# Release of the expert output row buffers to ScalarE, and the bounds on the loaded pass count

A Trainium2 kernel in raw Bass, reviewed for correctness before it was run.

## The reference

~~~python
import math
import jax, jax.numpy as jnp
from jax import lax
import numpy as np
D_MODEL = 1024
BATCH = 1
SEQ = 512
DEPTH = 2
CHUNK = 64
Q_BLOCK = 128
EPS = 1e-6
ROPE_THETA = 10000.0
CONV_DIM = D_MODEL
CONV_W = 3
SSD_HEADS = 16
SSD_HEAD_DIM = 64
SSD_DIM = SSD_HEADS * SSD_HEAD_DIM
SSD_GROUPS = 2
SSD_STATE = 64
SSD_CONV_W = 4
SSD_CONV_DIM = SSD_DIM + 2 * SSD_GROUPS * SSD_STATE
IN_EVEN = 3 * CONV_DIM + SSD_DIM + SSD_CONV_DIM + SSD_HEADS
MIX_EVEN = CONV_DIM + SSD_DIM
DIFF_HEADS = 8
DIFF_HEAD_DIM = 64
D_FF = 2816
N_EXPERTS = 8
TOP_K = 2
MOE_BLOCK = 128
N_EVEN = (DEPTH + 1) // 2
N_ODD = DEPTH // 2
kernel_name = "hybrid_conv_ssd_diffattn_moe_trunk"
def rmsnorm(x, g):
    xf = x.astype(jnp.float32)
    xf = xf * lax.rsqrt(jnp.mean(xf * xf, axis=-1, keepdims=True) + EPS)
    return (xf * g.astype(jnp.float32)).astype(x.dtype)
def causal_dwconv(x, w):
    k, c = w.shape
    return lax.conv_general_dilated(
        x, w.astype(x.dtype)[:, None, :], window_strides=(1,), padding=[(k - 1, 0)],
        dimension_numbers=("NWC", "WIO", "NWC"), feature_group_count=c)
def swiglu(x, w_gate, w_up, w_down):
    return (jax.nn.silu(x @ w_gate) * (x @ w_up)) @ w_down
def ssd_scan(x, dt, a, bm, cm):
    b, s, g, r, p = x.shape
    n = bm.shape[-1]
    nc = s // CHUNK
    x = x.reshape(b, nc, CHUNK, g, r, p)
    dt = dt.reshape(b, nc, CHUNK, g, r)
    bm = bm.reshape(b, nc, CHUNK, g, n)
    cm = cm.reshape(b, nc, CHUNK, g, n)
    xdt = x * dt[..., None]
    a_cs = jnp.cumsum(jnp.moveaxis(dt * a, 2, -1), axis=-1)
    idx = jnp.arange(CHUNK)
    tri = idx[:, None] >= idx[None, :]
    seg = a_cs[..., :, None] - a_cs[..., None, :]
    decay = jnp.exp(jnp.where(tri, seg, -jnp.inf))
    cb = jnp.einsum("bclgn,bcsgn->bcgls", cm, bm)
    y_diag = jnp.einsum("bcgrls,bcsgrp->bclgrp", cb[:, :, :, None] * decay, xdt)
    decay_states = jnp.exp(a_cs[..., -1:] - a_cs)
    xw = xdt * jnp.moveaxis(decay_states, -1, 2)[..., None]
    states = jnp.einsum("bclgn,bclgrp->bcgrpn", bm, xw)
    chunk_decay = jnp.exp(a_cs[..., -1])
    def step(h, inp):
        st, dec = inp
        return h * dec[..., None, None] + st, h
    h0 = jnp.zeros((b, g, r, p, n), x.dtype)
    _, prev = lax.scan(step, h0, (jnp.moveaxis(states, 1, 0), jnp.moveaxis(chunk_decay, 1, 0)))
    prev = jnp.moveaxis(prev, 0, 1)
    y_off = jnp.einsum("bclgn,bcgrpn->bclgrp", cm, prev) * jnp.moveaxis(jnp.exp(a_cs), -1, 2)[..., None]
    return (y_diag + y_off).reshape(b, s, g, r, p)
def conv_ssd_mixer(h, w_in, conv_w, ssd_conv_w, ssd_conv_b, dt_bias, a_log, d_skip, ssd_norm_g, w_out):
    b, s, _ = h.shape
    proj = h @ w_in
    cuts = np.cumsum([CONV_DIM, CONV_DIM, CONV_DIM, SSD_DIM, SSD_CONV_DIM]).tolist()
    bg, cg, hv, z, xbc, dt_raw = jnp.split(proj, cuts, axis=-1)
    y_a = bg * causal_dwconv(cg * hv, conv_w)
    xbc = jax.nn.silu(causal_dwconv(xbc, ssd_conv_w) + ssd_conv_b.astype(xbc.dtype))
    xs, bm, cm = jnp.split(xbc, [SSD_DIM, SSD_DIM + SSD_GROUPS * SSD_STATE], axis=-1)
    r = SSD_HEADS // SSD_GROUPS
    f32 = jnp.float32
    dt = jax.nn.softplus(dt_raw.astype(f32) + dt_bias.astype(f32))
    a = -jnp.exp(a_log.astype(f32))
    xs5 = xs.astype(f32).reshape(b, s, SSD_GROUPS, r, SSD_HEAD_DIM)
    y = ssd_scan(xs5, dt.reshape(b, s, SSD_GROUPS, r), a.reshape(SSD_GROUPS, r),
                 bm.astype(f32).reshape(b, s, SSD_GROUPS, SSD_STATE),
                 cm.astype(f32).reshape(b, s, SSD_GROUPS, SSD_STATE))
    y = y + d_skip.astype(f32).reshape(SSD_GROUPS, r)[:, :, None] * xs5
    y = y.reshape(b, s, SSD_DIM) * jax.nn.silu(z.astype(f32))
    yg = y.reshape(b, s, SSD_GROUPS, SSD_DIM // SSD_GROUPS)
    yg = yg * lax.rsqrt(jnp.mean(yg * yg, axis=-1, keepdims=True) + EPS)
    y_b = (yg.reshape(b, s, SSD_DIM) * ssd_norm_g.astype(f32)).astype(h.dtype)
    return jnp.concatenate([y_a, y_b], axis=-1) @ w_out
def rope_tables(seq):
    inv = 1.0 / (ROPE_THETA ** (jnp.arange(0, DIFF_HEAD_DIM, 2, dtype=jnp.float32) / DIFF_HEAD_DIM))
    ang = jnp.arange(seq, dtype=jnp.float32)[:, None] * inv[None, :]
    return jnp.cos(ang), jnp.sin(ang)
def apply_rope(x, cos, sin):
    xf = x.astype(jnp.float32)
    half = xf.shape[-1] // 2
    x1, x2 = xf[..., :half], xf[..., half:]
    c, s_ = cos[None, :, None, :], sin[None, :, None, :]
    return jnp.concatenate([x1 * c - x2 * s_, x2 * c + x1 * s_], axis=-1).astype(x.dtype)
def diff_attention(h, w_qkv, q_norm, k_norm, lam_q1, lam_k1, lam_q2, lam_k2, sub_norm, w_o, lambda_init, cos, sin):
    b, s, _ = h.shape
    q, k, v = jnp.split(h @ w_qkv, 3, axis=-1)
    q = apply_rope(rmsnorm(q.reshape(b, s, 2 * DIFF_HEADS, DIFF_HEAD_DIM), q_norm), cos, sin)
    k = apply_rope(rmsnorm(k.reshape(b, s, 2 * DIFF_HEADS, DIFF_HEAD_DIM), k_norm), cos, sin)
    v = v.reshape(b, s, DIFF_HEADS, 2 * DIFF_HEAD_DIM)
    q = jnp.transpose(q, (0, 2, 1, 3))
    k = jnp.transpose(k, (0, 2, 1, 3))
    v = jnp.transpose(v, (0, 2, 1, 3))
    f32 = jnp.float32
    lam = (jnp.exp(jnp.sum(lam_q1.astype(f32) * lam_k1.astype(f32)))
           - jnp.exp(jnp.sum(lam_q2.astype(f32) * lam_k2.astype(f32))) + lambda_init)
    scale = 1.0 / math.sqrt(DIFF_HEAD_DIM)
    outs = []
    for q0 in range(0, s, Q_BLOCK):
        q1 = q0 + Q_BLOCK
        qb, kb, vb = q[:, :, q0:q1], k[:, :, :q1], v[:, :, :q1]
        sc = jnp.einsum("bhqd,bhkd->bhqk", qb, kb).astype(f32) * scale
        qpos = jnp.arange(q0, q1)
        kpos = jnp.arange(q1)
        mask = (kpos[None, :] // CHUNK) <= (qpos[:, None] // CHUNK)
        p = jax.nn.softmax(jnp.where(mask, sc, -jnp.inf), axis=-1)
        p = p.reshape(b, DIFF_HEADS, 2, Q_BLOCK, q1)
        a = p[:, :, 0] - lam * p[:, :, 1]
        outs.append(jnp.einsum("bhqk,bhkd->bhqd", a.astype(v.dtype), vb))
    o = jnp.concatenate(outs, axis=2)
    o = rmsnorm(o, sub_norm) * (1.0 - lambda_init)
    o = jnp.transpose(o, (0, 2, 1, 3)).reshape(b, s, DIFF_HEADS * 2 * DIFF_HEAD_DIM)
    return o @ w_o
def moe_swiglu(h, w_router, w_gate_e, w_up_e, w_down_e):
    b, s, d = h.shape
    t = b * s
    xf = h.reshape(t, d)
    logits = (xf @ w_router).astype(jnp.float32)
    top_logit, top_idx = lax.top_k(logits, TOP_K)
    gates = jax.nn.softmax(top_logit, axis=-1)
    flat_e = top_idx.reshape(-1)
    flat_tok = jnp.repeat(jnp.arange(t, dtype=jnp.int32), TOP_K)
    flat_g = gates.reshape(-1)
    order = jnp.argsort(flat_e)
    se, st, sg = flat_e[order], flat_tok[order], flat_g[order]
    counts = jnp.bincount(flat_e, length=N_EXPERTS)
    starts = jnp.cumsum(counts) - counts
    padded = (counts + MOE_BLOCK - 1) // MOE_BLOCK * MOE_BLOCK
    pends = jnp.cumsum(padded)
    pstarts = pends - padded
    n_assign = t * TOP_K
    dest = pstarts[se] + (jnp.arange(n_assign) - starts[se])
    cap = n_assign + N_EXPERTS * MOE_BLOCK
    n_blocks = cap // MOE_BLOCK
    slot_tok = jnp.full((cap,), t, jnp.int32).at[dest].set(st)
    slot_gate = jnp.zeros((cap,), jnp.float32).at[dest].set(sg)
    block_e = jnp.minimum(jnp.searchsorted(pends, jnp.arange(n_blocks) * MOE_BLOCK, side="right"), N_EXPERTS - 1)
    xpad = jnp.concatenate([xf, jnp.zeros((1, d), xf.dtype)], axis=0)
    xb = xpad[slot_tok].reshape(n_blocks, MOE_BLOCK, d)
    def expert_block(args):
        xblk, e = args
        return swiglu(xblk, w_gate_e[e], w_up_e[e], w_down_e[e])
    yb = lax.map(expert_block, (xb, block_e)).reshape(cap, d)
    out = jnp.zeros((t + 1, d), jnp.float32).at[slot_tok].add(yb.astype(jnp.float32) * slot_gate[:, None])
    return out[:t].astype(h.dtype).reshape(b, s, d)
def setup_inputs(seed: int = 0) -> dict:
    key = jax.random.key(seed)
    ks = iter(jax.random.split(key, 48))
    f32 = jnp.float32
    def normal(shape, scale):
        return jax.random.normal(next(ks), shape, f32) * scale
    def gain(shape):
        return 1.0 + normal(shape, 0.02)
    D, F, E = D_MODEL, D_FF, N_EXPERTS
    dt0 = jnp.exp(jax.random.uniform(next(ks), (N_EVEN, SSD_HEADS), f32) * (math.log(0.1) - math.log(0.001)) + math.log(0.001))
    inp = {
        "x": normal((BATCH, SEQ, D), 1.0),
        "even_norm_mix": gain((N_EVEN, D)),
        "even_w_in": normal((N_EVEN, D, IN_EVEN), D ** -0.5),
        "even_conv_w": normal((N_EVEN, CONV_W, CONV_DIM), CONV_W ** -0.5),
        "ssd_conv_w": normal((N_EVEN, SSD_CONV_W, SSD_CONV_DIM), SSD_CONV_W ** -0.5),
        "ssd_conv_b": normal((N_EVEN, SSD_CONV_DIM), 0.02),
        "ssd_dt_bias": dt0 + jnp.log(-jnp.expm1(-dt0)),
        "ssd_a_log": jnp.log(jax.random.uniform(next(ks), (N_EVEN, SSD_HEADS), f32, 1.0, 16.0)),
        "ssd_d": gain((N_EVEN, SSD_HEADS)),
        "ssd_norm_g": gain((N_EVEN, SSD_DIM)),
        "even_w_out": normal((N_EVEN, MIX_EVEN, D), MIX_EVEN ** -0.5),
        "even_norm_ffn": gain((N_EVEN, D)),
        "ffn_w_gate": normal((N_EVEN, D, F), D ** -0.5),
        "ffn_w_up": normal((N_EVEN, D, F), D ** -0.5),
        "ffn_w_down": normal((N_EVEN, F, D), F ** -0.5),
        "odd_norm_mix": gain((N_ODD, D)),
        "attn_w_qkv": normal((N_ODD, D, 3 * D), D ** -0.5),
        "attn_q_norm": gain((N_ODD, DIFF_HEAD_DIM)),
        "attn_k_norm": gain((N_ODD, DIFF_HEAD_DIM)),
        "attn_lambda_q1": normal((N_ODD, DIFF_HEAD_DIM), 0.1),
        "attn_lambda_k1": normal((N_ODD, DIFF_HEAD_DIM), 0.1),
        "attn_lambda_q2": normal((N_ODD, DIFF_HEAD_DIM), 0.1),
        "attn_lambda_k2": normal((N_ODD, DIFF_HEAD_DIM), 0.1),
        "attn_sub_norm": gain((N_ODD, 2 * DIFF_HEAD_DIM)),
        "attn_w_o": normal((N_ODD, D, D), D ** -0.5),
        "odd_norm_ffn": gain((N_ODD, D)),
        "moe_w_router": normal((N_ODD, D, E), D ** -0.5),
        "moe_w_gate": normal((N_ODD, E, D, F), D ** -0.5),
        "moe_w_up": normal((N_ODD, E, D, F), D ** -0.5),
        "moe_w_down": normal((N_ODD, E, F, D), F ** -0.5),
    }
    return inp
def reference(x, even_norm_mix, even_w_in, even_conv_w, ssd_conv_w, ssd_conv_b, ssd_dt_bias, ssd_a_log,
              ssd_d, ssd_norm_g, even_w_out, even_norm_ffn, ffn_w_gate, ffn_w_up, ffn_w_down,
              odd_norm_mix, attn_w_qkv, attn_q_norm, attn_k_norm, attn_lambda_q1, attn_lambda_k1,
              attn_lambda_q2, attn_lambda_k2, attn_sub_norm, attn_w_o, odd_norm_ffn,
              moe_w_router, moe_w_gate, moe_w_up, moe_w_down):
    cos, sin = rope_tables(x.shape[1])
    for layer in range(DEPTH):
        i = layer // 2
        if layer % 2 == 0:
            h = rmsnorm(x, even_norm_mix[i])
            x = x + conv_ssd_mixer(h, even_w_in[i], even_conv_w[i], ssd_conv_w[i], ssd_conv_b[i],
                                   ssd_dt_bias[i], ssd_a_log[i], ssd_d[i], ssd_norm_g[i], even_w_out[i])
            h = rmsnorm(x, even_norm_ffn[i])
            x = x + swiglu(h, ffn_w_gate[i], ffn_w_up[i], ffn_w_down[i])
        else:
            lambda_init = 0.8 - 0.6 * math.exp(-0.3 * layer)
            h = rmsnorm(x, odd_norm_mix[i])
            x = x + diff_attention(h, attn_w_qkv[i], attn_q_norm[i], attn_k_norm[i], attn_lambda_q1[i],
                                   attn_lambda_k1[i], attn_lambda_q2[i], attn_lambda_k2[i], attn_sub_norm[i],
                                   attn_w_o[i], lambda_init, cos, sin)
            h = rmsnorm(x, odd_norm_ffn[i])
            x = x + moe_swiglu(h, moe_w_router[i], moe_w_gate[i], moe_w_up[i], moe_w_down[i])
    return x
_drawn_inputs = setup_inputs
def setup_inputs(seed=0):
    import zlib
    import numpy as np
    out = dict(_drawn_inputs(seed))
    spreads = {}
    factors = {'ssd_norm_g': 2.799,
     'even_norm_ffn': 2.736,
     'attn_q_norm': 3.157,
     'attn_k_norm': 4.298,
     'attn_lambda_q1': 3.038,
     'attn_lambda_k1': 3.929,
     'attn_lambda_k2': 3.842,
     'attn_sub_norm': 21.672,
     'odd_norm_ffn': 8.0}
    for name, (base, spread) in spreads.items():
        noise = np.random.default_rng([zlib.crc32(name.encode()), seed]).standard_normal(out[name].shape)
        drawn = base * np.exp(spread * noise) if base else spread * noise
        out[name] = __import__('jax').numpy.asarray(drawn.astype(out[name].dtype))
    for name, factor in factors.items():
        out[name] = (out[name] * factor).astype(out[name].dtype)
    return out
~~~

## The kernel before

This version passed the check below.

Parts that the change does not touch are left out, as marked.

~~~python
import math
import numpy as np
import concourse.bass as bass
from concourse import mybir
F32 = mybir.dt.float32
F32R = mybir.dt.float32r
I32 = mybir.dt.int32
U32 = mybir.dt.uint32
ALU = mybir.AluOpType
ACT = mybir.ActivationFunctionType
AX = mybir.AxisListType
P = 128
D = 1024
SEQ = 512
NT = SEQ // P
KD = D // P
EPS = 1e-6
SSD_HEADS, SSD_HD, SSD_N = 16, 64, 64
GROUP_HEADS = SSD_HEADS // 2
XBC_TILES = (D + 4 * SSD_N) // P
COL_CG, COL_HV, COL_Z, COL_XBC = D, 2 * D, 3 * D, 4 * D
COL_END = 4 * D + XBC_TILES * P + SSD_HEADS
HEADS, HD = 16, 64
PAIRS = HEADS // 2
SCALE = 1.0 / math.sqrt(HD)
LAMBDA_INIT = 0.8 - 0.6 * math.exp(-0.3)
NEG = -1e30
FF = 2816
FT = FF // P
HALF_FT = FT // 2
HALF_UNITS = (HALF_FT + 1) // 2
E = 8
CAP = 160
MAXPASS = (2 * SEQ + E * (CAP - 1)) // CAP
ROUNDS = FT // 2
WSLOTS = 4
RAW_SLOTS = 4
HL_SLOTS = 4
AHEAD = 3
UNIT = KD * P
U_XBC = 0
U_DT = U_XBC + XBC_TILES
U_Z = U_DT + 1
U_A = U_Z + 8
U_OUT = U_A + 3 * KD
U_FF = U_OUT + 16
FF_HALF = 2 * HALF_FT + 2 * HALF_UNITS
U_QKV = U_FF + 2 * FF_HALF
U_WO = U_QKV + 24
N_UNITS = U_WO + 8
G_Z, G_OUT, G_DOWN, G_QKV, G_WO = 0, 2, 4, 8, 14
R_CONV, R_SCONV, R_SBIAS = 0, 3 * KD, 3 * KD + 4 * XBC_TILES
N_ROWS = R_SBIAS + XBC_TILES
def build_trunk(nc, t, y_dram):
    base = (nc.sbuf_base + 63) // 64 * 64
    top = nc.sbuf_usable_end
    def place(name, shape, dtype, offset):
        n = int(np.prod(shape[1:])) * 4
        assert base + offset + n <= top, (name, base + offset + n - top)
        return nc.alloc_sbuf_tensor_at(name, shape, dtype, offset=base + offset), offset + n
    K4 = 4096
    x_sb, o = place("x_sb", [P, NT, D], F32, 0)
    act_a_hi, o = place("act_a_hi", [P, KD, SEQ], F32R, o)
    act_a_lo, o_b = place("act_a_lo", [P, KD, SEQ], F32R, o)
    act_b_hi, o = place("act_b_hi", [P, KD, SEQ], F32R, o_b)
    act_b_lo, o = place("act_b_lo", [P, KD, SEQ], F32R, o)
    raw, o = place("raw", [P, RAW_SLOTS, UNIT], F32, o)
    w_hi, o = place("w_hi", [P, HL_SLOTS, UNIT], F32R, o)
# ... lines 69 to 78 left out
    scratch = o
    xbcT, o = place("xbcT", [P, XBC_TILES, SEQ], F32, scratch)
    zs, o = place("zs", [P, NT, D], F32, o)
    xs, o = place("xs", [P, D], F32, o)
# ... lines 83 to 92 left out
    conv_in, o = place("conv_in", [P, 520], F32, o_conv)
    conv_acc, cg_sb = htmp[:, 0:SEQ], htmp[:, SEQ:2 * SEQ]
    o_xs = scratch + XBC_TILES * SEQ * 4 + NT * D * 4
    xbc_in, o2 = place("xbc_in", [P, 2, 516], F32, o_xs)
    xbc_acc, o2 = place("xbc_acc", [P, 2, SEQ], F32, o2)
    dt_rows, o2 = place("dt_rows", [P, SEQ], F32, o2)
    rows_sb, o2 = place("rows_sb", [P, P], F32, o2)
    ff_hi, o = place("ff_hi", [P, HALF_FT, SEQ], F32R, scratch)
    ff_lo, o = place("ff_lo", [P, HALF_FT, SEQ], F32R, o)
    ff_gate, o = place("ff_gate", [P, 2, SEQ], F32, o)
    ff_val, o = place("ff_val", [P, 2, SEQ], F32, o)
    q_tok, o = place("q_tok", [P, NT, D], F32, scratch)
    k_tok, o = place("k_tok", [P, NT, D], F32, o)
# ... lines 106 to 110 left out
    head_ss, o = place("head_ss", [P, 64], F32, o)
    rot_tmp, o = place("rot_tmp", [P, SEQ], F32, o_b)
    rot_sum, o = place("rot_sum", [P, SEQ], F32, o)
    sq_tmp, o = place("sq_tmp", [P, SEQ], F32, o)
    qT, o = place("qT", [P, KD, SEQ], F32, SEQ * NT * 4 * 2)
    kT, o = place("kT", [P, KD, SEQ], F32, o)
    probs, o = place("probs", [P, 2, 2, SEQ], F32, scratch)
    diff, o = place("diff", [P, 2, SEQ], F32, o)
    diffT, o = place("diffT", [P, 2, SEQ], F32, o)
    soft, o3 = place("soft", [P, 2, 8], F32, scratch + 64 * 1024 // 1)
    o_tok, o = place("o_tok", [P, NT, D], F32, scratch + NT * D * 4)
    ps = nc.alloc_psum_tensor("ps", [P, 8, 512], F32)
    def flat(ap):
        return ap.bitcast(F32)
    sems = {}
    def sem(name):
        sems[name] = nc.alloc_semaphore(name)
        return sems[name]
    unit_in = [sem(f"unit_in{i}") for i in range(RAW_SLOTS)]
    hi_done, lo_done, unit_used = sem("hi_done"), sem("lo_done"), sem("unit_used")
# ... lines 131 to 159 left out
    def feature_unit(w, c):
        return w[:, c:c + P].rearrange("(k p) n -> p k n", p=P), (KD, P)
    def token_unit(w, k0, c, n=2):
        return w[k0 * P:(k0 + n) * P, c:c + 512].rearrange("(k p) n -> p k n", p=P), (n, 512)
    w_in, w_out = t["even_w_in"][0], t["even_w_out"][0]
    w_gate, w_up, w_down = t["ffn_w_gate"][0], t["ffn_w_up"][0], t["ffn_w_down"][0]
# ... lines 166 to 179 left out
    def size(u):
        return units[u][1][0] * units[u][1][1]
    gains = [t["even_norm_mix"], t["ssd_norm_g"], t["even_norm_ffn"], t["odd_norm_mix"]]
    block = nc.Block()
# ... lines 184 to 228 left out
    def _(pe):
# ... lines 230 to 254 left out
        def of(hi, lo, k0=0):
            return lambda k, tt: (hi[:, k - k0, tt * P:(tt + 1) * P], lo[:, k - k0, tt * P:(tt + 1) * P])
        def turn(n, source, first_bank):
            for tt in range(NT):
# ... lines 259 to 352 left out
        def mixed(k, tt):
            return of(act_b_hi, act_b_lo)(k, tt) if k < KD else of(act_a_hi, act_a_lo, KD)(k, tt)
        token_out(G_OUT, U_OUT, 2 * KD, mixed)
        token_out(G_OUT + 1, U_OUT + 8, 2 * KD, mixed)
# ... lines 357 to 395 left out
        N = len(items)
# ... lines 397 to 434 left out
    def _(act):
# ... lines 436 to 578 left out
        N = len(items)
# ... lines 580 to 606 left out
    def _(pool):
# ... lines 608 to 625 left out
        def heads(ap, lo, n):
            return ap[:, lo:lo + n].unsqueeze(2).to_broadcast([P, n, SSD_HD])
        def ssd_first(c):
            d = dts[:, 1, c * 16:c * 16 + 16]
# ... lines 630 to 672 left out
    def _(dve):
# ... lines 674 to 694 left out
        def col(r):
            return cols[:, r:r + 1]
        def add_to_x(g, last_unit, c0):
            dve.wait_ge(unit_used, last_unit + 1)
# ... lines 699 to 762 left out
        def ssd_second(c):
            def grouped(ap):
                return ap.rearrange("p (h d) -> p h d", h=GROUP_HEADS)
            def spread(rows, lo):
                return es[rows, lo:lo + 8].unsqueeze(2).to_broadcast([rows.stop - rows.start, 8, SSD_HD])
            every = slice(0, P)
            dve.wait_ge(ssd_out, c + 1)
# ... lines 770 to 875 left out
                dve.drain()
                dve.tensor_tensor(tot, tot, tmp, ALU.add)
                dve.wait_ge(qk_root, n + 1)
                dve.reciprocal(head_ss[:, 16:24], head_ss[:, 8:16])
                dve.drain()
                dve.tensor_tensor(dst[:, tt, 512 * (g % 2):512 * (g % 2) + 512].rearrange("p (h d) -> p h d", h=8),
                                  tot, head_ss[:, 16:24].unsqueeze(2).to_broadcast([P, 8, HD]),
                                  ALU.mult).then_inc(qk_ready, 1)
                dve.drain()
        items = [(pair, i) for pair in range(PAIRS) for i in range(NT)]
        N = len(items)
        dve.wait_ge(qk_turned, 16)
        for n in range(N + 2):
            if n < N:
                pair, i = items[n]
                w = P * (i + 1)
                s2 = soft[:, n % 2, :]
                dve.wait_ge(scores_done, n + 1)
                for m in range(2):
                    dve.reduce_max(s2[:, 4 + m:5 + m], ps[:, 2 * (n % 2) + m, 0:w], AX.X)
                dve.drain()
                dve.tensor_scalar(s2[:, 0:2], s2[:, 4:6], -SCALE, None, ALU.mult).then_inc(bias_ready, 1)
            if 1 <= n <= N:
                pair, i = items[n - 1]
                w = P * (i + 1)
                b = (n - 1) % 2
                s2 = soft[:, b, :]
                dve.wait_ge(exp_done, 2 * n)
                dve.reciprocal(s2[:, 4:6], s2[:, 2:4])
                dve.drain()
                dve.tensor_scalar(s2[:, 5:6], s2[:, 5:6], stat[:, 61:62], None, ALU.mult)
                if n >= 3:
                    dve.wait_ge(diff_turned, n - 2)
                dve.tensor_scalar(diff[:, b, 0:w], probs[:, b, 0, 0:w], s2[:, 4:5], None, ALU.mult)
                dve.drain()
                dve.scalar_tensor_tensor(diff[:, b, 0:w], probs[:, b, 1, 0:w], s2[:, 5:6], diff[:, b, 0:w],
                                         ALU.mult, ALU.add).then_inc(diff_ready, 1)
            if n >= 2:
                pair, i = items[n - 2]
                dve.wait_ge(heads_out, n - 1)
                dve.tensor_copy(o_tok[:, i, pair * P:(pair + 1) * P], ps[:, 6 + n % 2, 0:P]).then_inc(heads_evac, 1)
        for tt in range(NT):
            dve.drain()
            dve.tensor_tensor(htmp[:], o_tok[:, tt, :], o_tok[:, tt, :], ALU.mult)
            dve.drain()
            dve.reduce_sum(head_ss[:, 8 * tt:8 * tt + 8], htmp[:].rearrange("p (h d) -> p h d", h=8), AX.X)
        dve.drain().then_inc(o_sq, 1)
        dve.wait_ge(o_rms, 1)
        dve.reciprocal(head_ss[:, 32:64], head_ss[:, 32:64])
        dve.tensor_scalar(att_small[:, 6 * HD:8 * HD], att_small[:, 6 * HD:8 * HD], 1.0 - LAMBDA_INIT, None, ALU.mult)
        dve.drain()
        for tt in range(NT):
            v = o_tok[:, tt, :].rearrange("p (h d) -> p h d", h=8)
            dve.tensor_tensor(v, v, head_ss[:, 32 + 8 * tt:40 + 8 * tt].unsqueeze(2).to_broadcast([P, 8, P]), ALU.mult)
            dve.drain()
            dve.tensor_tensor(v, v, att_small[:, 6 * HD:8 * HD].unsqueeze(1).to_broadcast([P, 8, P]),
                              ALU.mult).then_inc(h_ready, 1)
            if tt >= 1:
                turned_low(4, tt - 1, act_b_hi, act_b_lo)
        turned_low(4, NT - 1, act_b_hi, act_b_lo)
        for g in range(2):
            add_to_x(G_WO + g, U_WO + 4 * g + 3, 512 * g)
    block.__exit__(None, None, None)
    return dict(x_sb=x_sb, sem=sem, place=place, ps=ps, acc_evac=acc_evac)
def build_experts(nc, t, out, place, sem, x_sb, ps, y_dram):
    slot_tok = nc.dram_tensor("slot_tok", ((MAXPASS + 1) * CAP, 1), I32, kind="Internal").ap()
    h_dram = nc.dram_tensor("h_rows", (SEQ, D), F32, kind="Internal").ap()
    CAP2 = CAP - P
    w_gate, o = place("w_gate", [P, WSLOTS, KD, 2 * P], F32, NT * D * 4)
    w_up, o = place("w_up", [P, WSLOTS, KD, 2 * P], F32, o)
    w_down, o_ring = place("w_down", [P, WSLOTS, 2, D], F32, o)
    y_got, _ = place("y_got", [P, 2 * NT, D], F32, NT * D * 4)
    xT, o = place("xT", [P, KD, CAP], F32, o_ring)
    xT_next, o = place("xT_next", [P, KD, CAP], F32, o)
    hid, o = place("hid", [P, FT, CAP], F32, o)
    silu_g, o = place("silu_g", [P, 2, CAP], F32, o)
    yT, o = place("yT", [P, KD, CAP], F32, o)
    x_rows, o = place("x_rows", [P, D], F32, o)
    x_rows2, o = place("x_rows2", [P, D], F32, o)
    y_rows, o = place("y_rows_sb", [P, D], F32, o)
    y_rows2, o = place("y_rows2_sb", [P, D], F32, o)
    hT, _ = place("hT", [P, KD, SEQ], F32, o_ring)
    h_tok, o = place("h_tok", [P, 2, D], F32, o)
    gain, o = place("gain_moe", [P, D], F32, o)
    w_router, o = place("w_router", [P, KD, E], F32, o)
    ident, o = place("ident_moe", [P, P], F32, o)
    ones, o = place("ones_moe", [P, P], F32, o)
    t_lt, o = place("t_lt", [P, P], F32, o)
    rt, o = place("rt", [P, 512], F32, o)
    idx, o = place("idx", [P, 32], I32, o)
    top_i, o = place("top_i", [P, NT, 8], U32, o)
    def cut(lo, n):
        return rt[:, lo:lo + n]
    stat, logits, tops = cut(0, 16), cut(16, 32), cut(48, 32)
    chosen, onehot = cut(80, 8), cut(96, 64)
    sel, rank, cnt = cut(160, 32), cut(192, 32), cut(224, 8)
    nb, end, first = cut(232, 8), cut(240, 8), cut(248, 8)
    slot_f, gate, iota_e, iota_w, pass_f = cut(256, 8), cut(264, 8), cut(272, 8), cut(280, 16), cut(296, 16)
    work, gdiff, eps = cut(320, 64), cut(384, 12), cut(400, 1)
    ones8 = cut(408, 8)
    slot_i, slot_y, tok_i, npass_i, pass_i = idx[:, 0:8], idx[:, 8:16], idx[:, 16:20], idx[:, 20:21], None
    idx_a, idx_b = idx[:, 21:22], idx[:, 22:23]
    pass_t, o = place("pass_t", [P, 16], I32, o)
    zero_i, o = place("zero_i", [P, 32], I32, o)
    moe_in, set_up, rms, h_made, h_sent = (sem("moe_in"), sem("set_up"), sem("moe_rms"), sem("h_made"),
                                           [sem("h_sent0"), sem("h_sent1")])
    h_turned, hT_made, routed = sem("h_turned"), sem("hT_made"), sem("routed")
    gate_diff, gate_exp, sel_made, ranked = sem("gate_diff"), sem("gate_exp"), sem("sel_made"), sem("ranked")
    slots_made, passes_made, table_zero, scattered = (sem("slots_made"), sem("passes_made"),
                                                      sem("table_zero"), sem("scattered"))
    idx_in, rows_got = sem("idx_in"), sem("rows_got")
    x_turned, x_copied, xT_made = sem("x_turned"), sem("x_copied"), sem("xT_made")
    w_in = [sem(f"w_in{s}") for s in range(WSLOTS)]
    tile_done, silu_done, hid_made = sem("tile_done"), sem("silu_done"), sem("hid_made")
    down_done, acc_read = sem("down_done"), sem("acc_read")
    y_turned, y_copied, y_stored = sem("y_turned"), sem("y_copied"), sem("y_stored")
    pool_step = sem("pool_step")
    y_back = [sem(f"y_back{i}") for i in range(2 * NT)]
    out_made, out_stored = sem("out_made"), sem("out_stored")
    def uses(s):
        return (ROUNDS - s + WSLOTS - 1) // WSLOTS
    def last_use(s):
        return s + WSLOTS * (uses(s) - 1)
    def n_passes(eng):
        return eng.value_load(npass_i[0:1, :], min_val=0, max_val=MAXPASS)
    block = nc.Block()
    block.__enter__()
    @block.sync
    def _(sp):
        sp.dma_start(gain[:], t["odd_norm_ffn"][0].partition_broadcast(P)).then_inc(moe_in, 16)
        sp.dma_start(w_router[:], t["moe_w_router"][0].rearrange("(k p) e -> p k e", p=P)).then_inc(moe_in, 16)
        for tt in range(NT):
            sp.wait_ge(h_made, tt + 1)
            sp.dma_start(h_dram[tt * P:(tt + 1) * P, :], h_tok[:, tt % 2, :]).then_inc(h_sent[tt % 2], 16)
        sp.wait_ge(passes_made, 1)
        n = n_passes(sp)
        with sp.Fori(0, MAXPASS) as w:
            with sp.If(w < n):
                e = sp.value_load(pass_t[0:1, bass.ds(w, 1)], min_val=0, max_val=E - 1)
                for r in range(ROUNDS):
                    s = r % WSLOTS
                    free = r - WSLOTS + 1 + ROUNDS if r >= WSLOTS else last_use(s) + 1
                    sp.wait_ge(down_done, w * ROUNDS + free)
                    c = slice(2 * P * r, 2 * P * (r + 1))
                    sp.dma_start(w_gate[:, s], t["moe_w_gate"][0][e, :, c].rearrange("(k p) n -> p k n", p=P)
                                 ).then_inc(w_in[s], 16)
                    sp.dma_start(w_up[:, s], t["moe_w_up"][0][e, :, c].rearrange("(k p) n -> p k n", p=P)
                                 ).then_inc(w_in[s], 16)
                    sp.dma_start(w_down[:, s], t["moe_w_down"][0][e, c, :].rearrange("(k p) n -> p k n", p=P)
                                 ).then_inc(w_in[s], 16)
                    if r == 5:
                        sp.wait_ge(y_copied, 2 * w + 2)
                        sp.dma_start(y_dram[bass.ds(w * CAP, P), :], y_rows[:]).then_inc(y_stored, 16)
                        sp.dma_start(y_dram[bass.ds(w * CAP + P, CAP2), :], y_rows2[0:CAP2, :]).then_inc(y_stored, 16)
        sp.wait_ge(y_copied, 2 * n + 2)
        sp.dma_start(y_dram[bass.ds(n * CAP, P), :], y_rows[:]).then_inc(y_stored, 16)
        sp.dma_start(y_dram[bass.ds(n * CAP + P, CAP2), :], y_rows2[0:CAP2, :]).then_inc(y_stored, 16)
        for tt in range(NT):
            sp.wait_ge(out_made, tt + 1)
            sp.dma_start(out[0, tt * P:(tt + 1) * P, :], x_sb[:, tt, :]).then_inc(out_stored, 16)
        sp.wait_ge(out_stored, 16 * NT)
    @block.tensor
    def _(pe):
        pe.sem_inc(down_done, ROUNDS)
        pe.wait_ge(set_up, 1)
        for tt in range(NT):
            pe.wait_ge(h_made, tt + 1)
            for half in range(2):
                b = (2 * tt + half) % 4
                if 2 * tt + half >= 4:
                    pe.wait_ge(hT_made, 2 * tt + half - 3)
                for j in range(4):
                    c = (4 * half + j) * P
                    mm = pe.transpose(ps[:, b, j * P:(j + 1) * P], h_tok[:, tt % 2, c:c + P], ident[:])
                mm.then_inc(h_turned, 1)
        pe.wait_ge(hT_made, 8)
        pe.wait_ge(moe_in, 32)
        for tt in range(NT):
            for k in range(KD):
                mm = pe.matmul(ps[:, 4, 8 * tt:8 * tt + 8], hT[:, k, tt * P:(tt + 1) * P], w_router[:, k, :],
                               start=(k == 0), stop=(k == KD - 1))
        mm.then_inc(routed, 1)
        pe.wait_ge(sel_made, 1)
        for tt in range(NT):
            for u in range(tt + 1):
                pe.matmul(ps[:, 5, 8 * tt:8 * tt + 8], (t_lt if u == tt else ones)[:], sel[:, 8 * u:8 * u + 8],
                          start=(u == 0), stop=(u == tt))
        for u in range(NT):
            mm = pe.matmul(ps[:, 5, 32:40], ones[:], sel[:, 8 * u:8 * u + 8], start=(u == 0), stop=(u == NT - 1))
        mm.then_inc(ranked, 1)
        def turn_x_main():
            for k in range(KD):
                mm = pe.transpose(ps[:, 6 + k // 4, (k % 4) * P:(k % 4 + 1) * P], x_rows[:, k * P:(k + 1) * P], ident[:])
            mm.then_inc(x_turned, 1)
        def turn_x_rest():
            for k in range(KD):
                mm = pe.transpose(ps[:, 6, k * CAP2:(k + 1) * CAP2], x_rows2[0:CAP2, k * P:(k + 1) * P],
                                  ident[0:CAP2, 0:CAP2])
            mm.then_inc(x_turned, 1)
        def turn_y(lo, n):
            for k in range(KD):
                mm = pe.transpose(ps[0:n, 6 + k // 4, (k % 4) * P:(k % 4 + 1) * P], yT[:, k, lo:lo + n], ident[:])
            mm.then_inc(y_turned, 1)
        pe.wait_ge(rows_got, 32)
        turn_x_main()
        pe.wait_ge(x_copied, 1)
        turn_x_rest()
        n = n_passes(pe)
        with pe.Fori(0, MAXPASS) as w:
            with pe.If(w < n):
                def hidden(f):
                    s = (f // 2) % WSLOTS
                    c = (f % 2) * P
                    b = 3 + f % 3
                    if f % 2 == 0:
                        pe.wait_ge(w_in[s], w * (48 * uses(s)) + 48 * (f // 2 // WSLOTS + 1))
                    pe.wait_ge(hid_made, w * FT + (FT, FT - 2, FT - 1)[f] if f < 3 else w * FT + (FT + f - 2))
                    for i, wt in enumerate((w_gate, w_up)):
                        for k in range(KD):
                            mm = pe.matmul(ps[:, b, i * CAP:(i + 1) * CAP], wt[:, s, k, c:c + P], xT[:, k, :],
                                           start=(k == 0), stop=(k == KD - 1))
                    mm.then_inc(tile_done, 1)
                def down(r):
                    s = r % WSLOTS
                    pe.wait_ge(hid_made, w * FT + (FT + 2 * r + 2))
                    for f in (2 * r, 2 * r + 1):
                        for d in range(KD):
                            mm = pe.matmul(ps[:, d // 3, (d % 3) * CAP:(d % 3 + 1) * CAP],
                                           w_down[:, s, f % 2, d * P:(d + 1) * P], hid[:, f, :],
                                           start=(f == 0 and d % 3 == 0), stop=(f == FT - 1),
                                           skip_group_check=True)
                    mm.then_inc(down_done, 1)
                pe.wait_ge(xT_made, w + 1)
                for r in range(ROUNDS):
                    if r == 7:
                        pe.wait_ge(x_copied, w * 2 + 3)
                    hidden(2 * r)
                    hidden(2 * r + 1)
                    if r == 1:
                        pe.wait_ge(acc_read, w + 1)
                        pe.wait_ge(x_copied, w * 2 + 2)
                        turn_y(0, P)
                    if r == 2:
                        pe.wait_ge(y_copied, w * 2 + 1)
                        turn_y(P, CAP2)
                    if r == 5:
                        pe.wait_ge(y_copied, w * 2 + 2)
                        pe.wait_ge(rows_got, w * 32 + 64)
                        turn_x_main()
                    if r == 7:
                        turn_x_rest()
                    if r >= 1:
                        down(r - 1)
                down(ROUNDS - 1)
        pe.wait_ge(acc_read, n + 1)
        turn_y(0, P)
        pe.wait_ge(y_copied, 2 * n + 1)
        turn_y(P, CAP2)
    @block.scalar
    def _(act):
        act.wait_ge(set_up, 1)
        squares = ps[:, 6:8, :].rearrange("p a b -> p (a b)")
        for tt in range(NT):
            act.drain()
            act.activation(squares, x_sb[:, tt, :], ACT.Square, accum_out=stat[:, tt:tt + 1])
        act.drain()
        act.activation(stat[:, 4:8], stat[:, 0:4], ACT.Sqrt, scale=1.0 / D, bias=eps).then_inc(rms, 1)
        for i in range(2 * NT):
            act.wait_ge(h_turned, i + 1)
            act.activation(hT[:, 4 * (i % 2):4 * (i % 2) + 4, (i // 2) * P:(i // 2 + 1) * P],
                           ps[:, i % 4, :].rearrange("p (a b) -> p a b", a=4), ACT.Copy).then_inc(hT_made, 1)
        act.wait_ge(gate_diff, 1)
        act.activation(gdiff[:, 4:8], gdiff[:, 0:4], ACT.Exp).then_inc(gate_exp, 1)
        act.wait_ge(passes_made, 1)
        n = n_passes(act)
        def copy_y(dst, rows):
            for h in range(2):
                ins = act.activation(dst[0:rows, 512 * h:512 * h + 512], ps[0:rows, 6 + h, :], ACT.Copy)
            ins.then_inc(y_copied, 1)
        with act.Fori(0, MAXPASS) as w:
            with act.If(w < n):
                for f in range(FT):
                    act.wait_ge(tile_done, w * FT + f + 1)
                    act.wait_ge(hid_made, w * FT + (f + FT - 1))
                    act.activation(silu_g[:, f % 2, :], ps[:, 3 + f % 3, 0:CAP], ACT.Silu).then_inc(silu_done, 1)
                    if f == 4:
                        act.wait_ge(y_turned, w * 2 + 1)
                        act.wait_ge(y_stored, w * 32)
                        copy_y(y_rows, P)
                    if f == 6:
                        act.wait_ge(y_turned, w * 2 + 2)
                        copy_y(y_rows2, CAP2)
        act.wait_ge(y_turned, 2 * n + 1)
        act.wait_ge(y_stored, 32 * n)
        copy_y(y_rows, P)
        act.wait_ge(y_turned, 2 * n + 2)
        copy_y(y_rows2, CAP2)
    @block.gpsimd
    def _(pool):
        pool.memset(zero_i[:], 0)
        pool.memset(ones[:], 1.0)
        pool.memset(ones8, 1.0)
        pool.memset(eps, EPS)
        pool.memset(ident[:], 0.0)
        pool.iota(iota_e, [[1, 8]], base=0, channel_multiplier=0, allow_small_or_imprecise_dtypes=True)
        pool.iota(iota_w, [[1, 16]], base=0, channel_multiplier=0, allow_small_or_imprecise_dtypes=True)
        pool.iota(tok_i, [[P, NT]], base=0, channel_multiplier=1)
        pool.drain()
        pool.affine_select(ident[:], ident[:], [[-1, P]], ALU.not_equal, 1.0, base=0, channel_multiplier=1)
        pool.affine_select(t_lt[:], ones[:], [[1, P]], ALU.is_gt, 0.0, base=0, channel_multiplier=-1)
        pool.drain().then_inc(set_up, 1)
        rows = (MAXPASS + 1) * CAP
        zp = next(p for p in range(P, 0, -1) if rows % p == 0)
        pool.dma_start(slot_tok.rearrange("(p a) o -> p (a o)", p=zp), zero_i[0:zp, 0:rows // zp]).then_inc(table_zero, 16)
        pool.wait_ge(table_zero, 16)
        pool.wait_ge(slots_made, 1)
        for j in range(2 * NT):
            pool.indirect_dma_start(slot_tok, bass.IndirectOffsetOnAxis(ap=slot_i[:, j:j + 1], axis=0),
                                    tok_i[:, j % NT:j % NT + 1], None).then_inc(scattered, 16)
        pool.wait_ge(scattered, 16 * 2 * NT)
        pool.wait_ge(h_sent[0], 32)
        pool.wait_ge(h_sent[1], 32)
        def gather():
            pool.indirect_dma_start(x_rows[:], None, h_dram,
                                    bass.IndirectOffsetOnAxis(ap=idx_a, axis=0)).then_inc(rows_got, 16)
            pool.indirect_dma_start(x_rows2[0:CAP2, :], None, h_dram,
                                    bass.IndirectOffsetOnAxis(ap=idx_b[0:CAP2, :], axis=0)).then_inc(rows_got, 16)
        pool.dma_start(idx_a, slot_tok[0:P, :]).then_inc(idx_in, 16)
        pool.dma_start(idx_b[0:CAP2, :], slot_tok[P:CAP, :]).then_inc(idx_in, 16)
        pool.wait_ge(idx_in, 32)
        gather()
        pool.wait_ge(passes_made, 1)
        n = n_passes(pool)
        with pool.Fori(0, MAXPASS) as w:
            with pool.If(w < n):
                pool.wait_ge(x_turned, w * 2 + 2)
                pool.sem_inc(pool_step, 1)
                pool.dma_start(idx_a, slot_tok[bass.ds(w * CAP + CAP, P), :]).then_inc(idx_in, 16)
                pool.dma_start(idx_b[0:CAP2, :], slot_tok[bass.ds(w * CAP + CAP + P, CAP2), :]).then_inc(idx_in, 16)
                pool.wait_ge(idx_in, w * 32 + 64)
                pool.sem_inc(pool_step, 1)
                gather()
        pool.wait_ge(y_stored, 32 * n + 32)
        pool.sem_inc(pool_step, 1)
        for j in range(2 * NT):
            pool.indirect_dma_start(y_got[:, j, :], None, y_dram,
                                    bass.IndirectOffsetOnAxis(ap=slot_y[:, j:j + 1], axis=0)).then_inc(y_back[j], 16)
    @block.vector
    def _(dve):
        dve.memset(yT[:], 0.0)
        dve.wait_ge(rms, 1)
        dve.reciprocal(stat[:, 4:8], stat[:, 4:8])
        dve.drain()
        dve.wait_ge(moe_in, 32)
        for tt in range(NT):
            if tt >= 2:
                dve.wait_ge(h_sent[tt % 2], 16)
                dve.wait_ge(h_turned, 2 * tt - 2)
            dve.scalar_tensor_tensor(h_tok[:, tt % 2, :], x_sb[:, tt, :], stat[:, 4 + tt:5 + tt], gain[:],
                                     ALU.mult, ALU.mult).then_inc(h_made, 1)
        dve.wait_ge(routed, 1)
        dve.tensor_copy(logits, ps[:, 4, 0:32])
        dve.drain()
        for tt in range(NT):
            lg = logits[:, 8 * tt:8 * tt + 8]
            dve.max(tops[:, 8 * tt:8 * tt + 8], lg)
        dve.drain()
        for tt in range(NT):
            dve.max_index(top_i[:, tt, :], tops[:, 8 * tt:8 * tt + 8], logits[:, 8 * tt:8 * tt + 8])
        top3 = tops.rearrange("p (t k) -> p t k", t=NT)
        dve.tensor_tensor(gdiff[:, 0:4].unsqueeze(2), top3[:, :, 1:2], top3[:, :, 0:1], ALU.subtract
                          ).then_inc(gate_diff, 1)
        dve.drain()
        for k in range(2):
            dve.tensor_copy(chosen[:, 4 * k:4 * k + 4].unsqueeze(2), top_i[:, :, k:k + 1])
        dve.drain()
        dve.tensor_tensor(onehot.rearrange("p (j e) -> p j e", j=8), iota_e.unsqueeze(1).to_broadcast([P, 8, 8]),
                          chosen.unsqueeze(2).to_broadcast([P, 8, 8]), ALU.is_equal)
        dve.drain()
        dve.tensor_tensor(sel, onehot[:, 0:32], onehot[:, 32:64], ALU.add).then_inc(sel_made, 1)
        dve.wait_ge(gate_exp, 1)
        dve.tensor_scalar(gdiff[:, 8:12], gdiff[:, 4:8], 1.0, None, ALU.add)
        dve.drain()
        dve.reciprocal(gate[:, 0:4], gdiff[:, 8:12])
        dve.drain()
        dve.tensor_tensor(gate[:, 4:8], gate[:, 0:4], gdiff[:, 4:8], ALU.mult)
        dve.wait_ge(ranked, 1)
        dve.tensor_copy(rank, ps[:, 5, 0:32])
        dve.tensor_copy(cnt, ps[:, 5, 32:40])
        dve.drain()
        dve.tensor_scalar(nb, cnt, 0.0, None, ALU.is_gt)
        for k in range(1, (SEQ + CAP - 1) // CAP):
            dve.drain()
            dve.scalar_tensor_tensor(nb, cnt, float(CAP * k), nb, ALU.is_gt, ALU.add)
        dve.drain()
        dve.tensor_tensor_scan(end, ones8, nb, 0.0, ALU.mult, ALU.add)
        dve.drain()
        dve.tensor_tensor(first, end, nb, ALU.subtract)
        dve.drain()
        dve.tensor_scalar(first, first, float(CAP), None, ALU.mult)
        dve.drain()
        r3 = rank.rearrange("p (t e) -> p t e", t=NT)
        dve.tensor_tensor(r3, r3, first.unsqueeze(1).to_broadcast([P, NT, E]), ALU.add)
        dve.drain()
        dve.tensor_tensor(work.rearrange("p (k j) -> p k j", k=2), onehot.rearrange("p (k j) -> p k j", k=2),
                          rank.unsqueeze(1).to_broadcast([P, 2, 32]), ALU.mult)
        dve.drain()
        dve.reduce_sum(slot_f, work.rearrange("p (j e) -> p j e", j=8), AX.X)
        dve.drain()
        dve.tensor_copy(slot_i, slot_f)
        dve.tensor_scalar(slot_y, slot_f, float(CAP), None, ALU.add)
        dve.drain().then_inc(slots_made, 1)
        dve.tensor_copy(npass_i, end[:, 7:8])
        dve.tensor_scalar(pass_f, iota_w, end[:, 0:1], None, ALU.is_ge)
        for e in range(1, E - 1):
# ... lines 1291 to 1295 left out
        dve.drain().then_inc(passes_made, 1)
        dve.sem_inc(hid_made, FT)
        n = n_passes(dve)
        def copy_x_main():
# ... lines 1300 to 1302 left out
        def copy_x_rest():
            dve.tensor_copy(xT_next[:, :, P:CAP], ps[:, 6, 0:KD * CAP2].rearrange("p (a b) -> p a b", a=KD)
                            ).then_inc(x_copied, 1)
        dve.wait_ge(x_turned, 1)
# ... lines 1307 to 1310 left out
        dve.tensor_copy(xT[:], xT_next[:]).then_inc(xT_made, 1)
        with dve.Fori(0, MAXPASS) as w:
            with dve.If(w < n):
                for f in range(FT):
                    dve.wait_ge(silu_done, w * FT + f + 1)
                    dve.tensor_tensor(hid[:, f, :], ps[:, 3 + f % 3, CAP:2 * CAP], silu_g[:, f % 2, :],
                                      ALU.mult).then_inc(hid_made, 1)
                    if f == 12:
# ... lines 1319 to 1326 left out
                for b in range(3):
                    m = min(3, KD - 3 * b)
                    dve.tensor_copy(yT[:, 3 * b:3 * b + m, :],
                                    ps[:, b, 0:m * CAP].rearrange("p (a b) -> p a b", a=m))
                dve.drain().then_inc(acc_read, 1)
        for tt in range(NT):
# ... lines 1333 to 1340 left out
INPUTS = ["x", "even_norm_mix", "even_w_in", "even_conv_w", "ssd_conv_w", "ssd_conv_b", "ssd_dt_bias", "ssd_a_log",
# ... lines 1342 to 1345 left out
def build(nc, t, out):
    y_dram = nc.dram_tensor("y_rows", ((MAXPASS + 1) * CAP, D), F32, kind="Internal").ap()
    r = build_trunk(nc, t, y_dram)
    build_experts(nc, t, out, r["place"], r["sem"], r["x_sb"], r["ps"], y_dram)
def rope_table():
    inv = (1.0 / (10000.0 ** (np.arange(0, HD, 2, dtype=np.float32) / HD))).astype(np.float32)
    ang = np.arange(SEQ, dtype=np.float32)[:, None] * inv[None, :]
    return np.stack([np.cos(ang), np.sin(ang)], axis=1).astype(np.float32)
def kernel(**inputs):
    from concourse import bacc
# ... lines 1356 to 1358 left out
    for name in INPUTS:
        a = np.ascontiguousarray(inputs[name])
        arrays[f"in_{name}"] = a
        t[name] = nc.dram_tensor(f"in_{name}", a.shape, mybir.dt.from_np(a.dtype), kind="ExternalInput").ap()
    arrays["in_rope"] = rope_table()
    t["rope"] = nc.dram_tensor("in_rope", (SEQ, 2, HD // 2), F32, kind="ExternalInput").ap()
    out = nc.dram_tensor("out_x", (1, SEQ, D), F32, kind="ExternalOutput").ap()
    build(nc, t, out)
    return run_bass_kernel_spmd(nc, [arrays], core_ids=[0]).results[0]["out_x"]
~~~

## The change

In the expert loop, ScalarE must not overwrite `y_rows` and `y_rows2` until the stores of the previous pass have read them. Instead of waiting on the DMA semaphore `y_stored` directly, ScalarE now waits on a new one-step-per-pass semaphore `y_free`, which the sync engine raises once both stores of a pass have landed. TensorE seeds it with one step so that the first pass can start. The loaded pass count also gets its true lower bound, since 1024 assignments in blocks of 160 need at least seven passes.

~~~diff
--- before.py
+++ after.py
@@ -987,18 +987,18 @@
     x_turned, x_copied, xT_made = sem("x_turned"), sem("x_copied"), sem("xT_made")
     w_in = [sem(f"w_in{s}") for s in range(WSLOTS)]
     tile_done, silu_done, hid_made = sem("tile_done"), sem("silu_done"), sem("hid_made")
     down_done, acc_read = sem("down_done"), sem("acc_read")
-    y_turned, y_copied, y_stored = sem("y_turned"), sem("y_copied"), sem("y_stored")
+    y_turned, y_copied, y_stored, y_free = sem("y_turned"), sem("y_copied"), sem("y_stored"), sem("y_free")
     pool_step = sem("pool_step")
     y_back = [sem(f"y_back{i}") for i in range(2 * NT)]
     out_made, out_stored = sem("out_made"), sem("out_stored")
     def uses(s):
         return (ROUNDS - s + WSLOTS - 1) // WSLOTS
     def last_use(s):
         return s + WSLOTS * (uses(s) - 1)
     def n_passes(eng):
-        return eng.value_load(npass_i[0:1, :], min_val=0, max_val=MAXPASS)
+        return eng.value_load(npass_i[0:1, :], min_val=(2 * SEQ + CAP - 1) // CAP, max_val=MAXPASS)
     block = nc.Block()
     block.__enter__()
     @block.sync
     def _(sp):
@@ -1026,8 +1026,11 @@
                     if r == 5:
                         sp.wait_ge(y_copied, 2 * w + 2)
                         sp.dma_start(y_dram[bass.ds(w * CAP, P), :], y_rows[:]).then_inc(y_stored, 16)
                         sp.dma_start(y_dram[bass.ds(w * CAP + P, CAP2), :], y_rows2[0:CAP2, :]).then_inc(y_stored, 16)
+                    if r == 9:
+                        sp.wait_ge(y_stored, w * 32 + 32)
+                        sp.sem_inc(y_free, 1)
         sp.wait_ge(y_copied, 2 * n + 2)
         sp.dma_start(y_dram[bass.ds(n * CAP, P), :], y_rows[:]).then_inc(y_stored, 16)
         sp.dma_start(y_dram[bass.ds(n * CAP + P, CAP2), :], y_rows2[0:CAP2, :]).then_inc(y_stored, 16)
         for tt in range(NT):
@@ -1036,8 +1039,9 @@
         sp.wait_ge(out_stored, 16 * NT)
     @block.tensor
     def _(pe):
         pe.sem_inc(down_done, ROUNDS)
+        pe.sem_inc(y_free, 1)
         pe.wait_ge(set_up, 1)
         for tt in range(NT):
             pe.wait_ge(h_made, tt + 1)
             for half in range(2):
@@ -1159,15 +1163,15 @@
                     act.wait_ge(hid_made, w * FT + (f + FT - 1))
                     act.activation(silu_g[:, f % 2, :], ps[:, 3 + f % 3, 0:CAP], ACT.Silu).then_inc(silu_done, 1)
                     if f == 4:
                         act.wait_ge(y_turned, w * 2 + 1)
-                        act.wait_ge(y_stored, w * 32)
+                        act.wait_ge(y_free, w + 1)
                         copy_y(y_rows, P)
                     if f == 6:
                         act.wait_ge(y_turned, w * 2 + 2)
                         copy_y(y_rows2, CAP2)
         act.wait_ge(y_turned, 2 * n + 1)
-        act.wait_ge(y_stored, 32 * n)
+        act.wait_ge(y_free, n + 1)
         copy_y(y_rows, P)
         act.wait_ge(y_turned, 2 * n + 2)
         copy_y(y_rows2, CAP2)
     @block.gpsimd
~~~

## The check

The check is the build for the chip, then a run in the instruction-level simulator with its race detector on. The run must end, and the outputs must be finite and agree with the reference within bounds. The ways it can end:

A. it passes
B. a data race: two accesses to the same memory (SBUF, PSUM or DRAM) that nothing orders, a PSUM bank conflict among them
C. a semaphore race: a wait that different increments can meet, or an increment or clear that is not ordered with a wait and can change what the wait sees
D. deadlock or hang: instructions wait on each other for ever, whether the build finds the cycle, the simulator stops, or the run times out
E. NaN or inf turns up in an output or on the way
F. wrong values: finite, but they differ from the reference by more than the check allows
G. a read of memory that was never written or still holds another tile's data, or an access out of bounds
H. the build refuses the kernel: no space, an operand or instruction that the hardware rules do not allow, or a check of the builder such as low-precision accumulation
I. the chip stops the program with an error

## The review, before the run

**Row buffers against their stores (highest risk).** ScalarE writes `y_rows` and `y_rows2` in `copy_y`, and the sync queue's DMAs read them. The old order was DMA, `y_stored`, ScalarE. The new order is DMA, `y_stored`, SP `sp.wait_ge(y_stored, w * 32 + 32)`, `sp.sem_inc(y_free, 1)`, then ScalarE `act.wait_ge(y_free, w + 1)`. The SP sequencer holds at the wait before it increments, so the chain is transitive. `y_rows2` is covered too, because its copy at `f == 6` follows the `f == 4` wait on the same engine and 32 counts both stores.

**Counts.** TensorE gives 1. SP gives one per executed pass, inside `sp.If(w < n)`.
- Before pass w the value can reach 1 + w, and the wait asks w + 1.
- After the loop it is 1 + n, and the wait asks n + 1.
- `ROUNDS` is 11, so `r == 9` is reached once in every executed pass.
- On `y_stored`, passes 0 to w have issued 2(w + 1) DMAs of 16, which is exactly 32w + 32. No later store is issued before SP leaves that wait, so no partial completion of another DMA can meet it.
- The Pool's `32 * n + 32` still matches the total with the tail stores.

**Two engines increment `y_free` (least trusted place).** The seed comes from TensorE, while `down_done` and `hid_made` are seeded by the engine that later increments them. The question is whether SP's increment could meet ScalarE's wait for 1 in place of the seed. SP's increment in pass 0 needs `y_stored` at 32, hence the stores, hence `y_copied` at 2, hence both ScalarE copies, which follow that very wait. So only the seed can meet it.

For general w, SP's increment of pass w comes after ScalarE's wait of pass w by the same path, so each wait has one possible set of increments. The seed also precedes all later TensorE work, and SP waits on real `down_done` steps from `r == 4` on. The two incrementers are therefore ordered independently as well.

**Deadlock.** SP now stops at `r == 9` until stores issued at `r == 5` finish. Those DMAs depend on no engine once issued. Only the `r == 10` weight load can be delayed.

ScalarE's wait in pass w needs SP to pass `r == 9` of pass w - 1. That needs `down_done` for `r = 9`: 9 - 4 + 1 + 11 = 17, the sixth down step of that pass. That step depends on ScalarE's work in pass w - 1 only, so there is no cycle. Pass 0 is released by the seed, and the tail wait by pass n - 1.

**Pass-count bound.** `(2 * SEQ + CAP - 1) // CAP` is 1183 // 160 = 7. `nb` sums the thresholds 0, 160, 320 and 480, which is ceil(count / 160) for counts up to 512. The counts sum to 1024, so the total is at least ceil(6.4) = 7. `MAXPASS` is 2296 // 160 = 14. The loaded value always lies in 7 to 14, so a runtime check on the bound would hold.

`w < n` with w in 0 to 13 cannot be folded to a constant. The tail rows end at most at 14 * 160 + 160 = 2400, the size of `y_dram`.

**Load ordering.** SP, ScalarE and Pool wait on `passes_made`. TensorE loads after `x_copied`, which VectorE raises after it has signalled `passes_made`. This is unchanged.

**Other points.** One more semaphore joins 45 in this block; the trunk's full list is not shown. `sem_inc` after a wait inside a loop already appears on Pool. No shape, dtype, PSUM bank or arithmetic changes. The PSUM banks 6 and 7 that `copy_y` reads remain ordered by `y_turned` and `y_copied`.

Chances: A 0.88, B 0.02, C 0.04, D 0.02, E 0.003, F 0.01, G 0.007, H 0.015, I 0.005.

Forecast: A.

## The result

The version passed the check.

## Which parts matter

Each of these was run through the same check:

- the change without its part at lines 1030 to 1030 (from `sp.wait_ge(y_copied, 2 * n + 2)`) of the kernel before: deadlocked ("DeadlockException: Deadlock detected! / simulate(): machine quiescent with 24 timeline(s) still parked — deadlock: /   core 0 I-10100: parked on SemWait { wait: SyncWait { sync_type: semaphore, id: 205, ant_name: Some("silu_done"), wait_mode: sem_ge_reg, wait_value: None, wait_reg: Some("DVE_tmp_10097") }, receive_overhead_ns: 7 }")
- the change without its part at lines 1163 to 1163 (from `act.wait_ge(y_stored, w * 32)`) of the kernel before: passed the check

## Why

**ScalarE's `copy_y` writes against the stores that read `y_rows` and `y_rows2`.** SP issues pass w's two stores at `r == 5`. At `r == 9` it runs `sp.wait_ge(y_stored, w * 32 + 32)` and then `sp.sem_inc(y_free, 1)`. ScalarE reaches `act.wait_ge(y_free, w + 1)` at `f == 4`, before it writes `y_rows`. Its write to `y_rows2` at `f == 6` follows in program order.

The value 32w + 32 needs every store of passes 0 to w in full, since each adds 16 and no later store has been issued. Had SP raised `y_free` without that wait, `y_free` by itself would no longer show that the stores had read the rows. That slip was not run.

**The counts on `y_free`.** TensorE's `pe.sem_inc(y_free, 1)` gives 1, and SP adds 1 per executed pass. Pass w can see 1 + w and needs w + 1. The tail can see 1 + n and needs n + 1.

The run without the `r == 9` part shows that the increment is needed. Then `y_free` stays at 1, so pass 0 gets through. In pass 1 ScalarE's order is:
- the `Silu` for `f == 4`, which brings `silu_done` to 22 + 5 = 27;
- the wait for `y_free` at 2.

VectorE's order in that pass is `dve.wait_ge(silu_done, w * FT + f + 1)`, then the multiply. At `f == 5` it needs 28. VectorE therefore waits for ScalarE, and ScalarE waits for an SP step that no longer exists. The printed line names `silu_done` and a VectorE register. It gives neither a value nor the other 23 timelines, so the pass comes from counting. At least seven passes run, so pass 1 is always reached.

**The seed.** SP's first increment needs the pass-0 stores. Those need `y_copied` at 2, which needs ScalarE past its first `y_free` wait. Only TensorE's seed can open that wait, so the two incrementing engines make no semaphore race there. At a later wait the same path puts SP's step of pass w behind ScalarE's wait of pass w, so the increments that can meet it are the seed and SP's steps of the earlier passes. By the count, dropping the seed would deadlock pass 0 (not run).

**The place of SP's wait.** It stands after the stores in SP's order. Before `r == 5`, it would ask for 32w + 32 when only 32w could arrive, and SP would stop for ever (not run).

**The in-loop wait on ScalarE.** With `act.wait_ge(y_stored, w * 32)` put back, the check still passed. That wait was also exact, because pass w's stores cannot be issued until ScalarE has gone past it. Inside the loop the new semaphore replaces an order that already held.

**The lower bound on the pass count.** 1183 // 160 is 7. Each expert's `nb` is its count divided by 160, rounded up, and the counts sum to 1024, so the total is at least seven. A bound above the true minimum could exclude a legal count (not run).

**Not settled.** The seed, the tail wait and the bound were not left out one at a time. No run shows a gain in time. Nothing shows whether the new bound affects the built program.

## On a chip

The simulator pass leaves actual DMA timing open, including how long SP stands at `r == 9` before it may issue the loads behind it. The Trainium skill's page "DMA: Bandwidth & Descriptors" says that only the full completion count shows that the data has landed, and the code waits for the full 32 per pass, so the order should carry over. No chip run is shown.

## The review in hindsight

The forecast of A was right. The deciding step was the `y_free` count of 1 + w against w + 1, together with the argument that SP's increment in pass 0 lies behind the very ScalarE wait it might have met. The run without the `r == 9` part agrees with that count: one seed opens pass 0 and nothing opens pass 1.

One sentence is too narrow: "Only the `r == 10` weight load can be delayed." SP runs in order, so the next pass's loads also stand behind the new wait. The deadlock conclusion is untouched, because stores already issued need no further step from any engine.

The review traced the old order but did not say that `act.wait_ge(y_stored, w * 32)` already sufficed in the loop, which the second run confirms for this check.

## What to carry to other kernels

When a wait on a DMA semaphore is replaced by a relayed one, count the seed and the relay's increments against every wait, the tail included: without the relay the run above deadlocked, and the printed line named another semaphore. Check that the relaying engine waits for the full completion count of all stores issued so far, and that this wait stands after the stores in its own order. When two engines increment one semaphore, show for each wait which increments can have happened by then.
